# A change to a kernel

A Trainium2 kernel in Tile. Each change is traced through the code before it is run; then its result is given, and at the end why.

## The inputs

From the reference program:

~~~python
D_MODEL = 1024
BATCH = 1
SEQ = 512
DEPTH = 1
CHUNK = 64
Q_BLOCK = 128
SB_HEADS = 8
SB_HEAD_DIM = 64
SB_WIDTH = SB_HEADS * SB_HEAD_DIM
HG_HEADS = 4
HG_HEAD_DIM = 128
HG_WIDTH = HG_HEADS * HG_HEAD_DIM
N_BRANCH = 2
D_FF = 4 * D_MODEL
IN_COLS = 3 * SB_WIDTH + 4 * HG_WIDTH + N_BRANCH * D_MODEL
EPS = 1e-6
DEPTH_2 = 2
GRID_W = 64
CTX_LEN = 256
N_MIXERS = 2
N_A = (DEPTH_2 + 1) // 2
N_B = DEPTH_2 // 2
MLA_HEADS = 8
QK_NOPE = 128
QK_ROPE = 64
V_DIM = 128
QK_DIM = QK_NOPE + QK_ROPE
Q_LORA = 384
KV_LORA = 256
ROPE_THETA = 10000.0
GM_CHUNK = 128
GM_GROUPS = 8
GM_HALF = 2 * D_MODEL
GM_GROUP_DIM = GM_HALF // GM_GROUPS
FFN_HIDDEN = 4 * D_MODEL
N_MOD = 6
_drawn_inputs = setup_inputs
def setup_inputs(seed=0):
    out = dict(first_inputs(seed))
    for name, value in second_inputs(seed + 1).items():
        if name != "x":
            out[name + "_2"] = value
    return out
def setup_inputs(seed=0):
    import zlib
    import numpy as np
    out = dict(_drawn_inputs(seed))
    spreads = {}
    factors = {'b_gate': 6.064,
     'lb_logits': 2.766,
     'hg_norm_g': 3.349,
     'ctx_2': 4.913,
     'norm_mix_g_2': 3.259,
     'mla_q_a_norm_2': 8.0,
     'mla_kv_a_norm_2': 8.0,
     'mla_q_norm_2': 8.0,
     'mla_k_norm_2': 8.0,
     'gm_ln_g_2': 5.454,
     'gm_ln_b_2': 24.207,
     'gm_bs_2': 5.698,
     'norm_ffn_g_2': 4.561}
    for name, (base, spread) in spreads.items():
        noise = np.random.default_rng([zlib.crc32(name.encode()), seed]).standard_normal(out[name].shape)
        drawn = base * np.exp(spread * noise) if base else spread * noise
        out[name] = __import__('jax').numpy.asarray(drawn.astype(out[name].dtype))
    for name, factor in factors.items():
        out[name] = (out[name] * factor).astype(out[name].dtype)
    return out
~~~

## The kernel

This version passes the check below. Parts that the changes do not touch are left out, as marked.

~~~python
from contextlib import ExitStack, contextmanager
import numpy as np
import concourse.bass as bass
import concourse.tile as tile
from concourse import mybir
F32 = mybir.dt.float32
F32R = mybir.dt.float32r
BF16 = mybir.dt.bfloat16
U32 = mybir.dt.uint32
I32 = mybir.dt.int32
AF = mybir.ActivationFunctionType
ALU = mybir.AluOpType
AX = mybir.AxisListType
PSUM = bass.MemoryType.PSUM
T = 512
TC = 256
EPS = 1e-6
ORDER = ("S0", "H0", "S1", "S2", "H1", "S3", "H2", "G0", "H3", "G1")
LEVELS = (64, 32, 16, 8, 4, 2, 1)
COLS = (
    ("g1", 8), ("bg", 16), ("lba", 4), ("lbb", 4), ("hgg", 4), ("g2", 8), ("gf", 8),
    ("ab0", 48), ("ab1", 48), ("nm0", 8), ("nm1", 8), ("nf0", 8), ("nf1", 8),
    ("qan", 3), ("kvan", 2), ("qnn", 1), ("qnp", 1), ("knn", 1), ("knp", 1), ("lng", 16), ("lnb", 16),
)
COL = {}
_at = 0
for _n, _w in COLS:
    COL[_n] = _at
    _at += _w
NCOL = _at
class Kernel:
    def __init__(self, ctx, tc, aps, tap=None):
        self.ctx, self.tc, self.nc, self.a = ctx, tc, tc.nc, aps
        self.tap = tap or (lambda *x: None)
    def S(self, n=T, dt=F32, name="t"):
        return self.sp.tile([128, n], dt, tag="s", name=name)
    def F(self, n=T, dt=F32, name="f", tag="f"):
        return self.fp.tile([128, n], dt, tag=tag, name=name, bufs=self.tags.get(tag))
    def P(self, name="ps"):
        return self.pp.tile([128, 512], F32, tag="ps", name=name)
    def O(self, name="po"):
        return self.pp.tile([128, 512], F32, tag="po", name=name)
    def Q(self, name="pq", tag="pq"):
        return self.pq.tile([128, 512], F32, tag=tag, name=name, bufs=self.banks[tag])
    @contextmanager
    def phase(self, name, banks, **tags):
        tc = self.tc
        with tc.tile_pool(name=f"f{name}", bufs=1, reuse_waits="tile") as self.fp, ExitStack() as es:
            self.tags, self.banks = tags, banks
            self.pq = es.enter_context(tc.tile_pool(name=f"q{name}", bufs=1, space=PSUM, reuse_waits="tile"))
            yield
    def col(self, name, i=0):
        c = COL[name] + i
        return self.cols[:, c:c + 1]
    def tt(self, out, a, b, op, eng=None):
        (eng or self.nc.vector).tensor_tensor(out=out, in0=a, in1=b, op=op)
    def stt(self, out, a, s, b, op0, op1, eng=None):
        (eng or self.nc.vector).scalar_tensor_tensor(out=out, in0=a, scalar=s, in1=b, op0=op0, op1=op1)
    def act(self, out, x, func, scale=1.0, bias=0.0, **k):
        self.nc.scalar.activation(out=out, in_=x, func=func, scale=scale, bias=bias, **k)
    def split_into(self, hi, lo, x, gain=None):
        nc = self.nc
        if gain is None:
            nc.scalar.copy(hi, x)
            self.tt(lo, x, hi.bitcast(F32), ALU.subtract)
        else:
            self.act(hi, x, AF.Copy, scale=gain)
            self.stt(lo, x, gain, hi.bitcast(F32), ALU.mult, ALU.subtract)
    def split(self, x, gain=None, n=T, tag=None):
        if tag is None:
            hi, lo = self.S(n, F32R, "hi"), self.S(n, F32R, "lo")
        else:
            hi, lo = self.F(n, F32R, "hi", tag), self.F(n, F32R, "lo", tag)
        self.split_into(hi, lo, x, gain)
        return hi, lo
    def wload(self, src):
        n = src.shape[-1]
        raw = self.wp.tile([128, 1024], F32, tag="wr", name="wr")[:, :n]
        self.last_load = self.nc.sync.dma_start(raw, src)
        hi = self.wp.tile([128, 1024], F32R, tag="wh", name="wh")[:, :n]
        lo = self.wp.tile([128, 1024], F32R, tag="wl", name="wl")[:, :n]
        self.split_into(hi, lo, raw)
        return hi, lo
    def wsplit(self, w, k, c=128):
        hi, lo = w
        return [(hi[:, i * c:(i + 1) * c], lo[:, i * c:(i + 1) * c]) for i in range(k)]
    def mm3(self, out, ls, rs, start=True, stop=True):
        n = len(ls)
        for i, ((lh, ll), (rh, rl)) in enumerate(zip(ls, rs)):
            self.nc.tensor.matmul(out, lh, rh, start=start and i == 0, stop=False)
            self.nc.tensor.matmul(out, lh, rl, start=False, stop=False)
            self.nc.tensor.matmul(out, ll, rh, start=False, stop=stop and i == n - 1)
    def mm(self, out, l, r, start=True, stop=True):
        self.nc.tensor.matmul(out, l, r, start=start, stop=stop)
    def recip(self, out, x):
        self.nc.vector.reciprocal(out=out, in_=x)
    class Sum:
        def __init__(self, k, n=T):
            self.k, self.n, self.acc = k, n, None
        def add(self, x, gain=1.0):
            k = self.k
            sq = k.S(self.n, name="sq")
            k.act(sq, x, AF.Square, scale=gain)
            if self.acc is None:
                self.acc = sq
            else:
                k.tt(self.acc, self.acc, sq, ALU.add)
    def small(self, n=8, dt=F32, name="c"):
        return self.cp.tile([128, 16], dt, tag="c", name=name)[:, :n]
    def sums(self, acc, n=T, bank=None):
        ps = (bank or self.P)()
        for t in range(n // 128):
            self.mm(ps[:, 2 * t:2 * t + 2], acc[:, 128 * t:128 * t + 128], self.ones[:, 0:2])
        return ps[:, :n // 64]
    def rsqrt(self, out, x, d):
        v = self.nc.vector
        a = self.small(16, name="ra")[:, :x.shape[1]]
        b = self.small(16, name="rb")[:, :x.shape[1]]
        v.tensor_scalar(out=a, in0=x, scalar1=1.0 / d, scalar2=EPS, op0=ALU.mult, op1=ALU.add)
        v.tensor_scalar(out=out.bitcast(I32), in0=a.bitcast(I32), scalar1=-0.5, scalar2=1597463007.0, op0=ALU.mult,
                        op1=ALU.add)
        for _ in range(3):
            self.tt(b, out, out, ALU.mult)
            self.stt(b, b, -0.5, a, ALU.mult, ALU.mult)
            self.stt(out, b, 1.5, out, ALU.add, ALU.mult)
    def spread(self, c, n=T, bank=None):
        k = n // 128
        d = self.S(n, name="diag")
        self.tt(d.rearrange("p (k c) -> p k c", c=128), self.ident[:, None, :].to_broadcast([128, k, 128]),
                c.rearrange("p (k two) -> p k two", two=2)[:, :, 0:1].to_broadcast([128, k, 128]), ALU.mult)
        ps = (bank or self.P)()
        self.mm(ps[:, :n], self.ones, d)
        return ps[:, :n]
    def rstd(self, acc, d, n=T, bank=None):
        c = self.small()[:, :n // 64]
        self.rsqrt(c, self.sums(acc, n, bank), d)
        return self.spread(c, n, bank)
    def mod_gain(self, norm, m, which):
        o = self.kp.tile([128, 8], F32, tag=f"mg{self.uid}", name="mg")
        self.uid += 1
        sc = m[:, 8 * which:8 * which + 8]
        c = COL[norm]
        self.stt(o, sc, 1.0, self.cols[:, c:c + 8], ALU.add, ALU.mult)
        return o
    def modulated(self, xs, r, gains, shifts, n=T, tags=None):
        out = []
        for k in range(8):
            t = self.S(n, name="mod")
            self.stt(t, xs[k], gains[:, k:k + 1], r, ALU.mult, ALU.mult)
            hi, lo = ((self.S(n, F32R, "hl") if tags is None else self.F(n, F32R, "hl", tags[(2 * k + i) % len(tags)]))
                      for i in range(2))
            self.act(hi, t, AF.Identity, bias=shifts[:, k:k + 1])
            self.stt(lo, t, shifts[:, k:k + 1], hi.bitcast(F32), ALU.add, ALU.subtract)
            out.append((hi, lo))
        return out
    def ada_begin(self):
        nc, a = self.nc, self.a
        self.sc = []
        for i in range(2):
            t = self.F(1024, F32, "silu", "silu")
            nc.sync.dma_start(t, a["cc"][i:i + 1, :].to_broadcast([128, 1024]))
            for j in range(2):
                v = t[:, j * 512:(j + 1) * 512]
                s = self.S(name="sg")
                self.act(s, v, AF.Sigmoid)
                self.tt(v, v, s, ALU.mult)
            self.sc.append(t)
    def ada(self, layer, lo, hi):
        nc = self.nc
        for n in range(lo, hi):
            w = self.wp.tile([128, 1024], F32, tag="wr", name="ada")
            nc.sync.dma_start(w, self.a["ada"][layer, n])
            outs = [(self.m[layer], self.sc[0])]
            if layer == 0 and n < 16:
                outs.append((self.m[2], self.sc[1]))
            for m, s in outs:
                d = self.F(1024, BF16, "adaj", "adaj")
                nc.vector.scalar_tensor_tensor(out=d, in0=w, scalar=1.0, in1=s, op0=ALU.mult, op1=ALU.mult,
                                               accum_out=m[:, n:n + 1])
        c = COL[f"ab{layer}"]
        for m in ([self.m[0]] if layer == 0 else [self.m[1]]):
            self.tt(m[:, lo:hi], m[:, lo:hi], self.cols[:, c + lo:c + hi], ALU.add)
        if layer == 0 and lo < 16:
            h = min(hi, 16)
            self.tt(self.m[2][:, lo:h], self.m[2][:, lo:h], self.cols[:, c + lo:c + h], ALU.add)
    def mlp(self, w1, w2, xs, add, scale=None, extra=None, final=None):
        step = [0]
        def ff1(g):
            r = []
            for j in range(8):
                w = self.wload(w1[g * 8 + j])
                ps = self.O() if j % 2 else self.P()
                self.mm3(ps, self.wsplit(w, 8), xs)
                t = self.F(name="relu", tag="relu")
                if scale is None:
                    self.nc.vector.tensor_scalar(out=t, in0=ps, scalar1=0.0, scalar2=None, op0=ALU.max)
                else:
                    self.stt(t, ps, 0.0, scale(), ALU.max, ALU.mult)
                self.act(t, t, AF.Square)
                r.append(self.split(t, tag="f"))
                if extra:
                    extra(step[0])
                    step[0] += 1
            return r
        def ff2(g, acts):
            for m in range(8):
                w = self.wload(w2[g * 8 + m])
                ps = self.Q()
                self.mm3(ps, self.wsplit(w, 8), acts)
                add(m, ps, g == 3)
                if extra:
                    extra(step[0])
                    step[0] += 1
        acts = ff1(0)
        for g in range(4):
            nx = ff1(g + 1) if g < 3 else None
            ff2(g, acts)
            acts = nx
    def run(self):
        nc, tc, ctx, a = self.nc, self.tc, self.ctx, self.a
        self.uid = 0
        self.kp = kp = ctx.enter_context(tc.tile_pool(name="const", bufs=1))
        self.wp = ctx.enter_context(tc.tile_pool(name="w", bufs=3))
        self.sp = ctx.enter_context(tc.tile_pool(name="s", bufs=30))
        self.cp = ctx.enter_context(tc.tile_pool(name="c", bufs=12))
        self.dp = ctx.enter_context(tc.tile_pool(name="d", bufs=1, space=bass.MemoryType.DRAM))
        self.pp = ctx.enter_context(tc.tile_pool(name="ps", bufs=2, space=PSUM))
        self.cols = kp.tile([128, NCOL], F32, tag="cols", name="cols")
        nc.sync.dma_start(self.cols, a["cols"])
        self.ones = kp.tile([128, 128], F32, tag="ones", name="ones")
        nc.vector.memset(self.ones, 1.0)
        self.eps = kp.tile([128, 1], F32, tag="eps", name="eps")
        nc.vector.memset(self.eps, EPS)
        self.ident = kp.tile([128, 128], F32, tag="ident", name="ident")
        nc.sync.dma_start(self.ident, a["ident"])
        self.m = m0, m1, mc = [kp.tile([128, 48], F32, tag=f"m{i}", name="m") for i in range(3)]
        with self.phase("a", dict(wT=3, o=1), xs=16, qv=8, sb=7, hg=16, hm=3, gate=4, lb=1):
            self.mixer_one()
        with self.phase("b", dict(pq=4), f=34, relu=3, silu=2, adaj=2):
            self.mlp_one()
        with self.phase("c", dict(pl=2, pc=1, o=1), cs=2, ckv0=4, ckv1=4, v=16, qz=4, qn=5, k0=8, k1=6, kp0=4, kp1=2, pt=4,
                        pr=4, sm=4, rq=2):
            self.mla(m0, mc)
        with self.phase("d", dict(pq=4), f=34, relu=3, silu=2, adaj=2):
            self.mla_out(m0)
            self.tap("x2", self.x)
            self.modulated_mlp(0, m0)
        self.tap("x3", self.x)
        with self.phase("e", dict(pq=4), f=38, big=3, st=4, mv=4, rv=4, b=2):
            self.gmlp(m1)
        self.tap("x4", self.x)
        with self.phase("f", dict(pq=4), f=40, relu=4):
            self.modulated_mlp(1, m1)
    def mlp_one(self):
        nc, a, h = self.nc, self.a, self.x
        xs = [self.split(h[m], self.col("g2", m)) for m in range(8)]
        self.tap("h", h)
        ssq, r2 = self.ss, []
        def scale():
            if not r2:
                r = self.S(name="rstd")
                nc.scalar.copy(r, self.rstd(ssq.acc, 1024))
                r2.append(r)
            return r2[0]
        self.ada_begin()
        s1, s2 = self.Sum(self), self.Sum(self)
        def add(m, ps, last):
            self.tt(h[m], h[m], ps, ALU.add)
            if last:
                s1.add(h[m])
                s2.add(h[m], self.col("gf", m))
        def extra(i):
            if 4 <= i < 52:
                self.ada(0, i - 4, i - 3)
        self.mlp(a["ff1"], a["ff2"], xs, add, scale, extra)
        self.tap("h2", h)
        c1, c2 = self.small(), self.small()
        p2 = self.sums(s2.acc)
        self.rsqrt(c1, self.sums(s1.acc), 1024)
        self.tt(c2, c1, p2, ALU.mult)
        self.tt(c2, c2, c1, ALU.mult)
        c3 = self.small()
        self.rsqrt(c3, c2, 1024)
        self.tt(c3, c3, c1, ALU.mult)
        self.h, self.c1, self.c2 = h, c1, c3
    def mixer_one(self):
        nc, tc, a = self.nc, self.tc, self.a
        xs, ssq = [], self.Sum(self)
        for k in range(8):
            x = self.S(name="x")
            nc.sync.dma_start(x, a["xT"][k])
            xs.append(self.split(x, self.col("g1", k), tag="xs"))
            ssq.add(x)
        state = {}
        def norm():
            if not state:
                state["r"] = self.S(name="rstd")
                nc.scalar.copy(state["r"], self.rstd(ssq.acc, 1024))
            return state["r"]
        def feat(m, name="u", tag="f"):
            w = self.wload(a["w_in"][m])
            ps = self.P()
            self.mm3(ps, self.wsplit(w, 8), xs)
            t = self.F(name=name, tag=tag)
            self.tt(t, ps, norm(), ALU.mult)
            return t
        qz = [self.F(T, F32R, "qz", "qv") for _ in range(4)]
        vz = [self.F(T, F32R, "vz", "qv") for _ in range(4)]
        for i in range(4):
            nc.gpsimd.memset((qz[i][64:128] if i < 2 else qz[i][0:64]).bitcast(F32), 0.0)
            o = 64 if i < 2 else 0
            nc.gpsimd.memset(vz[i].rearrange("p (t c) -> p t c", c=128)[:, :, o:o + 64].bitcast(F32), 0.0)
        osb, ohg, part, merged = [], [], [], []
        self.hgrn_begin()
        def gated(b, m, o, w, tag):
            t = feat(28 + 8 * b + m, "gate", tag)
            self.act(t, t, AF.Sigmoid, bias=self.col("bg", 8 * b + m))
            ps = self.Q("pg", "wT")
            self.mm3(ps, self.wsplit(self.wload(a[w][m]), 4), o)
            self.tt(t, t, ps, ALU.mult)
            return t
# ... lines 322 to 338 left out
        self.x, self.ss = [], self.Sum(self)
# ... lines 340 to 408 left out
        small = self.F(16, name="small", tag="lb")
# ... lines 410 to 421 left out
    def hgrn(self, h, f, iv, q, g):
# ... lines 423 to 430 left out
        self.act(k, f, AF.Sigmoid, scale=-1.0)
# ... lines 432 to 441 left out
        f2 = self.S(name="f2")
# ... lines 443 to 474 left out
        for l in range(8):
            ps = self.O("sc")
            if l < 7:
                w = LEVELS[l]
                x = self.F(name="x", tag="hg")
                B = lambda y: y.rearrange("p (c t) -> p c t", t=2 * w)
                ref = B(b)[:, :, w - 1:w].to_broadcast([128, T // (2 * w), w])
                self.tt(B(x)[:, :, 0:w], ref, B(b)[:, :, 0:w], ALU.subtract, nc.gpsimd)
                self.tt(B(x)[:, :, w:], B(b)[:, :, w:], ref, ALU.subtract, nc.gpsimd)
                self.act(x, x, AF.Exp)
                self.tt(B(x)[:, :, 0:w], B(x)[:, :, 0:w], B(k)[:, :, 0:w], ALU.mult)
                self.tt(B(x)[:, :, w:], B(x)[:, :, w:], B(q)[:, :, w:], ALU.mult)
                ls = rs = x
            else:
                ls, rs = k, q
            for j in range(4):
                c = slice(128 * j, 128 * j + 128)
                self.mm(ps[:, c], ls[:, c], rs[:, c])
            nc.vector.copy_predicated(C3(sT), masks[l], C3(ps))
        o = self.O("o")
        for j in range(4):
            c = slice(128 * j, 128 * j + 128)
            self.mm(o[:, c], v[j], sT[:, c], stop=j == 0)
            if j:
                self.mm(o[:, c], st[:, 128 * j - 128:128 * j], qe[:, c], start=False)
        self.tap(f"ohr{h}", [o])
        ss = self.Sum(self)
        ss.add(o)
        oo = self.S(name="oo")
        self.act(oo, o, AF.Copy, scale=self.col("hgg", h))
        self.tt(oo, oo, self.rstd(ss.acc, 128, bank=self.O), ALU.mult)
        self.tt(oo, oo, g, ALU.mult)
        self.tap(f"ohg{h}", [oo])
        return oo
    def residual(self, m, ps, gate):
        self.stt(self.x[m], ps, gate, self.x[m], ALU.mult, ALU.add)
    def modulated_mlp(self, layer, m):
        nc, a = self.nc, self.a
        r = self.rstd(self.ss.acc, 1024)
        xs = self.modulated(self.x, r, self.mod_gain(f"nf{layer}", m, 4), m[:, 24:32])
        self.ss = self.Sum(self)
        if layer == 0:
            self.ada_begin()
        def add(i, ps, last):
            self.residual(i, ps, m[:, 40 + i:41 + i])
            if last:
                if layer == 0:
                    self.ss.add(self.x[i])
                else:
                    nc.sync.dma_start(a["out"][i], self.x[i])
        def extra(i):
            if layer == 0 and 4 <= i < 52:
                self.ada(1, i - 4, i - 3)
        self.mlp(a["f1"][layer], a["f2"][layer], xs, add, None, extra)
    def mla(self, m, mc):
        nc, a = self.nc, self.a
        gs = self.mod_gain("nm0", m, 1)
        gh = self.kp.tile([128, 8], F32, tag="gh", name="gh")
        self.tt(gh, gs, self.cols[:, COL["gf"]:COL["gf"] + 8], ALU.mult)
        r = self.spread(self.c2)
        xs = self.modulated(self.h, r, gh, m[:, 0:8], tags=["pt"] * 4 + ["k0"] * 8 + ["kp0"] * 4)
        r = self.spread(self.c1)
        self.saved = self.dp.tile([8, 128, T], F32, tag="saved", name="saved")
        for k in range(8):
            self.stt(self.h[k], self.h[k], self.col("gf", k), r, ALU.mult, ALU.mult)
            nc.sync.dma_start(self.saved[k], self.h[k])
        self.tap("y1", self.h)
# ... lines 542 to 545 left out
        sel = self.kp.tile([128, 8], F32, tag="sel", name="sel")
        nc.sync.dma_start(sel, a["sel"])
        swap = [(i + 16) % 32 for i in range(32)]
        def rope(x):
            s = self.S(name="rot")
            nc.vector.stream_shuffle(s, x, swap)
            self.tt(s, s, sin, ALU.mult, nc.gpsimd)
            self.tt(x, x, cos, ALU.mult)
            self.tt(x, x, s, ALU.add)
        cq, ss = [], self.Sum(self)
        for i in range(3):
            w = self.wload(a["wq_a"][i])
            ps = self.P()
            self.mm3(ps, self.wsplit(w, 8), xs)
            ss.add(ps)
            cq.append(self.split(ps, self.col("qan", i)))
        rcq = self.kp.tile([128, 8], F32, tag="rcq", name="rcq")
        self.rsqrt(rcq, self.sums(ss.acc), 384)
        rb = rcq.rearrange("p (t two) -> p t two", two=2)[:, :, 0:1].to_broadcast([128, 4, 2])
        NS = (T, TC)
        def keys(xs, z):
            n = NS[z]
            raw, ss = [], self.Sum(self, n)
            for i in range(2):
                w = self.wload(a["wkv_a"][i])
                ps = self.P()
                self.mm3(ps[:, :n], self.wsplit(w, 8), xs)
                ss.add(ps[:, :n])
                t = self.S(n, name="ckv")
                self.act(t, ps[:, :n], AF.Copy, scale=self.col("kvan", i))
                raw.append(t)
            w = self.wload(a["wkv_a"][2])
            ps = self.P()
            self.mm3(ps[:, :n], self.wsplit(w, 8), xs)
            pe, pe2 = self.F(n, name="pe", tag=f"pe{z}"), self.F(n, name="pe2", tag=f"pz{z}")
            self.act(pe2, ps[:, :n], AF.Square)
            self.act(pe, ps[:, :n], AF.Copy, scale=self.col("knp"))
            r = self.rstd(ss.acc, 256, n)
            c = []
            for i in range(2):
                self.tt(raw[i], raw[i], r, ALU.mult)
                c.append(self.split(raw[i], n=n, tag=f"ckv{z}"))
            if z == 0:
# ... lines 589 to 605 left out
        H = lambda x: x.rearrange("p (h c) -> p h c", h=2)
        def prepare(p):
# ... lines 608 to 635 left out
            I = self.ident[:, None, :]
# ... lines 637 to 706 left out
        def attend(vs, kn, kpe, qn, q4, rq):
            for h in range(2):
                o = self.Q("o", "o")
                for half in range(2):
# ... lines 711 to 738 left out
                    for j in range(0, 6, 2):
                        ps = self.O(name="pT")
                        for b in range(2):
                            for i in range(2):
                                at = 256 * b + 128 * i
                                nc.tensor.transpose(ps[:, at:at + 128],
                                                    probs[i][:, 128 * (j + b):128 * (j + b) + 128], self.ident)
                        pt = self.split(ps, tag="pt")
                        c = slice(128 * h, 128 * h + 128)
                        for b in range(2):
                            v = vs[j + b]
                            self.mm3(o[:, 256 * half:256 * half + 256], [(v[0][:, c], v[1][:, c])],
                                     [(H(pt[0])[:, b], H(pt[1])[:, b])], start=j + b == 0, stop=j + b == 5)
                self.tap(f"om{len(self.o)}", [o])
                r = self.S(name="o")
                nc.scalar.copy(r, o)
                self.o.append(r)
        now = prepare(0)
        for p in range(4):
            nxt = prepare(p + 1) if p < 3 else None
            attend(*now)
            now = nxt
    def mla_out(self, m):
        nc = self.nc
        o = [self.split(x, tag="f") for x in self.o]
        self.ss, self.x = self.Sum(self), []
        for i in range(8):
            w = self.wload(self.a["wo"][i])
            ps = self.P()
            self.mm3(ps, self.wsplit(w, 8), o)
            x = self.S(name="x")
            nc.sync.dma_start(x, self.saved[i])
            self.x.append(x)
            self.residual(i, ps, m[:, 16 + i:17 + i])
            self.ss.add(x)
    def gmlp(self, m):
        nc, a = self.nc, self.a
        r = self.rstd(self.ss.acc, 1024)
        xs = self.modulated(self.x, r, self.mod_gain("nm1", m, 1), m[:, 0:8])
        ws = self.F(1024, name="ws", tag="big")
        nc.sync.dma_start(ws, a["gws"])
        bs = self.F(1024, name="bs", tag="big")
        nc.sync.dma_start(bs, a["gbs"].to_broadcast([128, 1024]))
        rs = self.F(1024, name="rs", tag="big")
        for i in range(2):
            ps = self.P()
            self.mm(ps, self.ones, ws[:, 512 * i:512 * i + 512])
            nc.scalar.copy(rs[:, 512 * i:512 * i + 512], ps)
        v = [[None] * 4 for _ in range(4)]
        st = [self.F(24, name="st", tag="st") for t in range(4)]
        for n in range(4):
            ps = [self.Q() for _ in range(4)]
            for kp in range(4):
                hi, lo = self.wload(a["gw_v"][n, kp])
                for t in range(4):
                    for i in range(2):
                        xh, xl = xs[2 * kp + i]
                        c = slice(128 * t, 128 * t + 128)
                        self.mm3(ps[t], [(xh[:, c], xl[:, c])],
                                 [(hi[:, 512 * i:512 * i + 512], lo[:, 512 * i:512 * i + 512])],
                                 start=kp == 0 and i == 0, stop=kp == 3 and i == 1)
            for t in range(4):
                v[t][n] = self.F(name="v")
                self.act(v[t][n], ps[t], AF.Gelu)
                nc.vector.bn_stats(out=st[t][:, 6 * n:6 * n + 6], in_=v[t][n])
        for t in range(4):
            mv = self.F(2, name="mv", tag="mv")
            nc.vector.bn_aggr(out=mv, in_=st[t])
            s = self.F(2, name="rv", tag="rv")
            self.rsqrt(s[:, 0:1], mv[:, 1:2], 1)
            for n in range(4):
                nc.vector.tensor_scalar(out=v[t][n], in0=v[t][n], scalar1=mv[:, 0:1], scalar2=s[:, 0:1],
                                        op0=ALU.subtract, op1=ALU.mult)
        um = []
        for c in range(16):
            w = self.wload(a["gw_u"][c])
            ps = self.P()
            self.mm3(ps, self.wsplit(w, 8), xs)
            u = self.S(name="gu")
            self.act(u, ps, AF.Gelu)
            g = c // 2
            gs = slice(128 * g, 128 * g + 128)
            pm = self.Q()
            for t in range(4):
                self.mm(pm[:, 128 * t:128 * t + 128], v[t][c // 4][:, 128 * (c % 4):128 * (c % 4) + 128], ws[:, gs])
            b = self.F(128, name="b", tag="b")
            self.stt(b, rs[:, gs], self.col("lnb", c), bs[:, gs], ALU.mult, ALU.add)
            t = self.S(name="mx")
            t3, p3 = (y.rearrange("p (n q) -> p n q", q=128) for y in (t, pm))
            self.stt(t3, p3, self.col("lng", c), b[:, None, :].to_broadcast([128, 4, 128]), ALU.mult, ALU.add)
            self.tt(u, u, t, ALU.mult)
            self.tap(f"um{c}", [u])
            um.append(self.split(u, tag="f"))
        self.ss = self.Sum(self)
        for i in range(8):
            ps = self.P()
            for g in range(2):
                w = self.wload(a["gw_o"][i, g])
                self.mm3(ps, self.wsplit(w, 8), um[8 * g:8 * g + 8], start=g == 0, stop=g == 1)
            self.residual(i, ps, m[:, 16 + i:17 + i])
            self.ss.add(self.x[i])
def _stat(w):
    k, m = w.shape
    return w.reshape(k // 128, 128, m // 128, 128).transpose(2, 1, 0, 3).reshape(m // 128, 128, k)
def _mov(w):
    k, n = w.shape
    return w.reshape(k // 256, 2, 128, n // 512, 512).transpose(3, 0, 2, 1, 4).reshape(n // 512, k // 256, 128, 1024)
def _down(w):
    return w.reshape(4, 8, 128, 8, 128).transpose(0, 3, 2, 1, 4).reshape(32, 128, 1024)
def _rope():
    half = 32
    inv = (np.float32(10000.0) ** (-np.arange(0, half, 2, dtype=np.float32) / np.float32(half))).astype(np.float32)
    row = np.repeat(np.arange(T // 64, dtype=np.float32), 64)
    col = np.tile(np.arange(64, dtype=np.float32), T // 64)
    ar, ac = row[:, None] * inv, col[:, None] * inv
    ang = np.concatenate([ar, ar, ac, ac], axis=1)
    sign = np.where((np.arange(64) // 16) % 2 == 0, -1.0, 1.0).astype(np.float32)
    return np.tile(np.cos(ang).T, (2, 1)), np.tile((np.sin(ang) * sign).T, (2, 1))
def layout(i):
    d = {}
    d["xT"] = i["x"][0].T.reshape(8, 128, T)
    d["ctxT"] = i["ctx_2"][0].T.reshape(8, 128, TC)
    d["w_in"] = _stat(i["w_in"][0])
    d["w_osb"], d["w_ohg"], d["w_out"] = (_stat(i[n][0]) for n in ("w_o_sb", "w_o_hg", "w_out"))
    d["ff1"], d["ff2"] = _stat(i["w_ff1"][0]), _down(i["w_ff2"][0])
    d["cc"] = np.stack([i["c_2"][0], i["c_ctx_2"]])
    d["ada"] = i["ada_w_2"].transpose(0, 2, 1).reshape(2, 48, 128, 1024)
# ... lines 866 to 886 left out
    vec = dict(g1=i["norm1_g"][0], bg=i["b_gate"][0], lba=lb[0], lbb=lb[1], hgg=i["hg_norm_g"][0],
# ... lines 888 to 890 left out
               qnn=qn[:128], qnp=np.tile(qn[128:], 2), knn=kn[:128], knp=np.tile(kn[128:], 2),
# ... lines 892 to 895 left out
    lo = np.arange(128) < 64
# ... lines 897 to 902 left out
def kernel(**inputs):
# ... lines 904 to 907 left out
    aps = {n[3:]: nc.dram_tensor(n, x.shape, mybir.dt.from_np(x.dtype), kind="ExternalInput").ap()
           for n, x in arrays.items()}
    aps["out"] = nc.dram_tensor("out_T", (8, 128, T), F32, kind="ExternalOutput").ap()
# ... lines 911 to 916 left out
~~~

## The check

Each version is built for the chip and then run in the instruction-level simulator with its race detector on. The run must end, and the outputs must be finite and agree with the reference within bounds. A version can fail by a data race, a semaphore race, a deadlock, NaN or inf, wrong values, a read of memory that it has not written, or a refusal by the build. The simulator fills memory that was never written with NaN and refuses most reads of bytes that still belong to an earlier tile. Tile gives a tile its slot at its first write; tiles of one tag take their slots in the order in which the code first writes them, while other ready work may be reordered; a deadlock over slots is found when the kernel is built. The race detector takes semaphore waits and drains, with what follows from them, as order. Queue order serves between TensorE's matmuls and transposes, except in the row-tile case below; on another engine it does not order a compute instruction's write after an earlier compute instruction's read, whatever the distance. It also counts as data races, when nothing orders them, two engines on one PSUM bank and 32-partition quadrant, reads included; two matmuls from different row tiles of one tiling mode into one bank and quadrant; and two Pool instructions in which different Q7 cores both read or both write the same 16 partitions, the cores being counted from each operand's start partition. A wait on an engine's compute instruction covers its earlier compute instructions. Most reads of SBUF or PSUM bytes last written under another tensor's name are refused, padding included.

## Change 1, to the kernel above

~~~diff
--- before.py
+++ after.py
@@ -16,6 +16,7 @@
 TC = 256
 EPS = 1e-6
 ORDER = ("S0", "H0", "S1", "S2", "H1", "S3", "H2", "G0", "H3", "G1")
+HALF = (slice(0, TC), slice(TC, T))
 LEVELS = (64, 32, 16, 8, 4, 2, 1)
 COLS = (
     ("g1", 8), ("bg", 16), ("lba", 4), ("lbb", 4), ("hgg", 4), ("g2", 8), ("gf", 8),
@@ -28,6 +29,8 @@
     COL[_n] = _at
     _at += _w
 NCOL = _at
+def cut(rs, c):
+    return [(h[:, c], l[:, c]) for h, l in rs]
 class Kernel:
     def __init__(self, ctx, tc, aps, tap=None):
         self.ctx, self.tc, self.nc, self.a = ctx, tc, tc.nc, aps
@@ -73,14 +76,24 @@
             hi, lo = self.F(n, F32R, "hi", tag), self.F(n, F32R, "lo", tag)
         self.split_into(hi, lo, x, gain)
         return hi, lo
-    def wload(self, src):
+    def wraw(self, src):
         n = src.shape[-1]
         raw = self.wp.tile([128, 1024], F32, tag="wr", name="wr")[:, :n]
         self.last_load = self.nc.sync.dma_start(raw, src)
+        return raw
+    def wload(self, src):
+        n = src.shape[-1]
+        raw = self.wraw(src)
         hi = self.wp.tile([128, 1024], F32R, tag="wh", name="wh")[:, :n]
         lo = self.wp.tile([128, 1024], F32R, tag="wl", name="wl")[:, :n]
         self.split_into(hi, lo, raw)
         return hi, lo
+    def wkeep(self, src):
+        raw, out = self.wraw(src), []
+        for i in range(2):
+            w = self.split(raw[:, 512 * i:512 * i + 512], tag="f")
+            out += self.wsplit(w, 4)
+        return out
     def wsplit(self, w, k, c=128):
         hi, lo = w
         return [(hi[:, i * c:(i + 1) * c], lo[:, i * c:(i + 1) * c]) for i in range(k)]
@@ -97,14 +110,14 @@
     class Sum:
         def __init__(self, k, n=T):
             self.k, self.n, self.acc = k, n, None
-        def add(self, x, gain=1.0):
+        def add(self, x, gain=1.0, c=slice(None)):
             k = self.k
             sq = k.S(self.n, name="sq")
-            k.act(sq, x, AF.Square, scale=gain)
+            k.act(sq[:, c], x[:, c], AF.Square, scale=gain)
             if self.acc is None:
                 self.acc = sq
             else:
-                k.tt(self.acc, self.acc, sq, ALU.add)
+                k.tt(self.acc[:, c], self.acc[:, c], sq[:, c], ALU.add)
     def small(self, n=8, dt=F32, name="c"):
         return self.cp.tile([128, 16], dt, tag="c", name=name)[:, :n]
     def sums(self, acc, n=T, bank=None):
@@ -115,10 +128,12 @@
     def rsqrt(self, out, x, d):
         v = self.nc.vector
         a = self.small(16, name="ra")[:, :x.shape[1]]
-        b = self.small(16, name="rb")[:, :x.shape[1]]
         v.tensor_scalar(out=a, in0=x, scalar1=1.0 / d, scalar2=EPS, op0=ALU.mult, op1=ALU.add)
-        v.tensor_scalar(out=out.bitcast(I32), in0=a.bitcast(I32), scalar1=-0.5, scalar2=1597463007.0, op0=ALU.mult,
-                        op1=ALU.add)
+        self.newton(out, a)
+    def newton(self, out, a):
+        b = self.small(16, name="rb")[:, :a.shape[1]]
+        self.nc.vector.tensor_scalar(out=out.bitcast(I32), in0=a.bitcast(I32), scalar1=-0.5, scalar2=1597463007.0,
+                                     op0=ALU.mult, op1=ALU.add)
         for _ in range(3):
             self.tt(b, out, out, ALU.mult)
             self.stt(b, b, -0.5, a, ALU.mult, ALU.mult)
@@ -142,6 +157,41 @@
         c = COL[norm]
         self.stt(o, sc, 1.0, self.cols[:, c:c + 8], ALU.add, ALU.mult)
         return o
+    def first(self, ps, ws, xs):
+        for c in HALF:
+            for p, w in zip(ps, ws):
+                self.mm3(p[:, c], w, cut(xs, c))
+    def down(self, srcs, rs, bank, add, done, whole=4):
+        for m in range(whole):
+            ps = bank()
+            for i, src in enumerate(srcs[m]):
+                self.mm3(ps, self.wsplit(self.wload(src), 8), rs[8 * i:8 * i + 8], i == 0, i == len(srcs[m]) - 1)
+            add(m, ps, slice(0, T))
+        kept = {}
+        for z, c in enumerate(HALF):
+            for m in range(whole, 8):
+                ps = bank()[:, :TC]
+                for i, src in enumerate(srcs[m]):
+                    if z == 0:
+                        kept[m, i] = self.wkeep(src)
+                    self.mm3(ps, kept[m, i], cut(rs[8 * i:8 * i + 8], c), i == 0, i == len(srcs[m]) - 1)
+                add(m, ps, c)
+            done(z)
+    def renorm(self, norm, m, which, layer=0):
+        self.xs = [(self.S(T, F32R, "hl"), self.S(T, F32R, "hl")) for _ in range(8)]
+        gains, shifts = self.mod_gain(norm, m, which + 1), m[:, 8 * which:8 * which + 8]
+        def done(z):
+            r = self.rstd(self.ss.acc[:, HALF[z]], 1024, TC)
+            self.modulate(self.xs, self.x, r, gains, shifts, HALF[z])
+        return done
+    def modulate(self, out, xs, r, gains, shifts, c):
+        n = c.stop - c.start
+        for k in range(8):
+            t = self.S(n, name="mod")
+            self.stt(t, xs[k][:, c], gains[:, k:k + 1], r, ALU.mult, ALU.mult)
+            hi, lo = (x[:, c] for x in out[k])
+            self.act(hi, t, AF.Identity, bias=shifts[:, k:k + 1])
+            self.stt(lo, t, shifts[:, k:k + 1], hi.bitcast(F32), ALU.add, ALU.subtract)
     def modulated(self, xs, r, gains, shifts, n=T, tags=None):
         out = []
         for k in range(8):
@@ -183,14 +233,25 @@
         if layer == 0 and lo < 16:
             h = min(hi, 16)
             self.tt(self.m[2][:, lo:h], self.m[2][:, lo:h], self.cols[:, c + lo:c + h], ALU.add)
-    def mlp(self, w1, w2, xs, add, scale=None, extra=None, final=None):
+    def mlp(self, w1, w2, xs, add, scale=None, extra=None, done=None):
         step = [0]
+        def tick():
+            if extra:
+                extra(step[0])
+                step[0] += 1
         def ff1(g):
             r = []
             for j in range(8):
-                w = self.wload(w1[g * 8 + j])
-                ps = self.O() if j % 2 else self.P()
-                self.mm3(ps, self.wsplit(w, 8), xs)
+                if g == 0 and done:
+                    if j == 0:
+                        ps3 = [self.P(), self.O(), self.P()]
+                        self.first(ps3, [self.wsplit(self.wload(w1[i]), 8) for i in range(3)], xs)
+                if g == 0 and done and j < 3:
+                    ps = ps3[j]
+                else:
+                    w = self.wload(w1[g * 8 + j])
+                    ps = self.O() if j % 2 else self.P()
+                    self.mm3(ps, self.wsplit(w, 8), xs)
                 t = self.F(name="relu", tag="relu")
                 if scale is None:
                     self.nc.vector.tensor_scalar(out=t, in0=ps, scalar1=0.0, scalar2=None, op0=ALU.max)
@@ -198,19 +259,19 @@
                     self.stt(t, ps, 0.0, scale(), ALU.max, ALU.mult)
                 self.act(t, t, AF.Square)
                 r.append(self.split(t, tag="f"))
-                if extra:
-                    extra(step[0])
-                    step[0] += 1
+                tick()
             return r
         def ff2(g, acts):
+            if g == 3 and done:
+                self.down([[w2[g * 8 + m]] for m in range(8)], acts, self.Q,
+                          lambda m, ps, c: add(m, ps, c, True), done)
+                return
             for m in range(8):
                 w = self.wload(w2[g * 8 + m])
                 ps = self.Q()
                 self.mm3(ps, self.wsplit(w, 8), acts)
-                add(m, ps, g == 3)
-                if extra:
-                    extra(step[0])
-                    step[0] += 1
+                add(m, ps, slice(0, T), g == 3)
+                tick()
         acts = ff1(0)
         for g in range(4):
             nx = ff1(g + 1) if g < 3 else None
@@ -264,25 +325,33 @@
             return r2[0]
         self.ada_begin()
         s1, s2 = self.Sum(self), self.Sum(self)
-        def add(m, ps, last):
-            self.tt(h[m], h[m], ps, ALU.add)
+        m0 = self.m[0]
+        def add(m, ps, c, last):
+            self.tt(h[m][:, c], h[m][:, c], ps, ALU.add)
             if last:
-                s1.add(h[m])
-                s2.add(h[m], self.col("gf", m))
+                s1.add(h[m], c=c)
+                s2.add(h[m], self.col("gf", m), c=c)
         def extra(i):
             if 4 <= i < 52:
                 self.ada(0, i - 4, i - 3)
-        self.mlp(a["ff1"], a["ff2"], xs, add, scale, extra)
+        self.c1 = self.kp.tile([128, 8], F32, tag="c1", name="c1")
+        gs = self.kp.tile([128, 8], F32, tag="gh", name="gh")
+        def done(z):
+            if z == 0:
+                self.xs = [(self.S(T, F32R, "hl"), self.S(T, F32R, "hl")) for _ in range(8)]
+                self.tt(gs, self.mod_gain("nm0", m0, 1), self.cols[:, COL["gf"]:COL["gf"] + 8], ALU.mult)
+            c = HALF[z]
+            a, e = self.small(16), self.small(16)
+            for i, x in enumerate((s1, s2)):
+                self.nc.vector.tensor_scalar(out=a[:, 4 * i:4 * i + 4], in0=self.sums(x.acc[:, c], TC), scalar1=1.0 / 1024,
+                                             scalar2=EPS if i == 0 else None, op0=ALU.mult, **(dict(op1=ALU.add) if i == 0 else {}))
+            self.stt(a[:, 4:8], a[:, 0:4], EPS, a[:, 4:8], ALU.mult, ALU.add)
+            self.newton(e[:, 0:8], a[:, 0:8])
+            self.nc.vector.tensor_copy(out=self.c1[:, 4 * z:4 * z + 4], in_=e[:, 0:4])
+            self.modulate(self.xs, h, self.spread(e[:, 4:8], TC), gs, m0[:, 0:8], c)
+        self.h = h
+        self.mlp(a["ff1"], a["ff2"], xs, add, scale, extra, done)
         self.tap("h2", h)
-        c1, c2 = self.small(), self.small()
-        p2 = self.sums(s2.acc)
-        self.rsqrt(c1, self.sums(s1.acc), 1024)
-        self.tt(c2, c1, p2, ALU.mult)
-        self.tt(c2, c2, c1, ALU.mult)
-        c3 = self.small()
-        self.rsqrt(c3, c2, 1024)
-        self.tt(c3, c3, c1, ALU.mult)
-        self.h, self.c1, self.c2 = h, c1, c3
     def mixer_one(self):
         nc, tc, a = self.nc, self.tc, self.a
         xs, ssq = [], self.Sum(self)
@@ -506,33 +575,33 @@
         self.tt(oo, oo, g, ALU.mult)
         self.tap(f"ohg{h}", [oo])
         return oo
-    def residual(self, m, ps, gate):
-        self.stt(self.x[m], ps, gate, self.x[m], ALU.mult, ALU.add)
+    def residual(self, m, ps, gate, c):
+        self.stt(self.x[m][:, c], ps, gate, self.x[m][:, c], ALU.mult, ALU.add)
     def modulated_mlp(self, layer, m):
         nc, a = self.nc, self.a
-        r = self.rstd(self.ss.acc, 1024)
-        xs = self.modulated(self.x, r, self.mod_gain(f"nf{layer}", m, 4), m[:, 24:32])
+        xs = self.xs
         self.ss = self.Sum(self)
         if layer == 0:
             self.ada_begin()
-        def add(i, ps, last):
-            self.residual(i, ps, m[:, 40 + i:41 + i])
+        def add(i, ps, c, last):
+            self.residual(i, ps, m[:, 40 + i:41 + i], c)
             if last:
                 if layer == 0:
-                    self.ss.add(self.x[i])
+                    self.ss.add(self.x[i], c=c)
                 else:
                     nc.sync.dma_start(a["out"][i], self.x[i])
         def extra(i):
             if layer == 0 and 4 <= i < 52:
                 self.ada(1, i - 4, i - 3)
-        self.mlp(a["f1"][layer], a["f2"][layer], xs, add, None, extra)
+        state = []
+        def done(z):
+            if not state:
+                state.append(self.renorm("nm1", self.m[1], 0))
+            state[0](z)
+        self.mlp(a["f1"][layer], a["f2"][layer], xs, add, None, extra, done if layer == 0 else None)
     def mla(self, m, mc):
         nc, a = self.nc, self.a
-        gs = self.mod_gain("nm0", m, 1)
-        gh = self.kp.tile([128, 8], F32, tag="gh", name="gh")
-        self.tt(gh, gs, self.cols[:, COL["gf"]:COL["gf"] + 8], ALU.mult)
-        r = self.spread(self.c2)
-        xs = self.modulated(self.h, r, gh, m[:, 0:8], tags=["pt"] * 4 + ["k0"] * 8 + ["kp0"] * 4)
+        xs = self.xs
         r = self.spread(self.c1)
         self.saved = self.dp.tile([8, 128, T], F32, tag="saved", name="saved")
         for k in range(8):
@@ -553,10 +622,10 @@
             self.tt(x, x, cos, ALU.mult)
             self.tt(x, x, s, ALU.add)
         cq, ss = [], self.Sum(self)
+        pq = [self.P(), self.O(), self.P()]
+        self.first(pq, [self.wsplit(self.wload(a["wq_a"][i]), 8) for i in range(3)], xs)
         for i in range(3):
-            w = self.wload(a["wq_a"][i])
-            ps = self.P()
-            self.mm3(ps, self.wsplit(w, 8), xs)
+            ps = pq[i]
             ss.add(ps)
             cq.append(self.split(ps, self.col("qan", i)))
         rcq = self.kp.tile([128, 8], F32, tag="rcq", name="rcq")
@@ -763,18 +832,16 @@
         o = [self.split(x, tag="f") for x in self.o]
         self.ss, self.x = self.Sum(self), []
         for i in range(8):
-            w = self.wload(self.a["wo"][i])
-            ps = self.P()
-            self.mm3(ps, self.wsplit(w, 8), o)
             x = self.S(name="x")
             nc.sync.dma_start(x, self.saved[i])
             self.x.append(x)
-            self.residual(i, ps, m[:, 16 + i:17 + i])
-            self.ss.add(x)
+        def add(i, ps, c):
+            self.residual(i, ps, m[:, 16 + i:17 + i], c)
+            self.ss.add(self.x[i], c=c)
+        self.down([[self.a["wo"][i]] for i in range(8)], o, self.P, add, self.renorm("nf0", m, 3))
     def gmlp(self, m):
         nc, a = self.nc, self.a
-        r = self.rstd(self.ss.acc, 1024)
-        xs = self.modulated(self.x, r, self.mod_gain("nm1", m, 1), m[:, 0:8])
+        xs = self.xs
         ws = self.F(1024, name="ws", tag="big")
         nc.sync.dma_start(ws, a["gws"])
         bs = self.F(1024, name="bs", tag="big")
@@ -788,9 +855,13 @@
         st = [self.F(24, name="st", tag="st") for t in range(4)]
         for n in range(4):
             ps = [self.Q() for _ in range(4)]
-            for kp in range(4):
-                hi, lo = self.wload(a["gw_v"][n, kp])
-                for t in range(4):
+            wv = {}
+            for kp, ts in (((0, (0, 1)), (1, (0, 1)), (2, (0, 1)), (0, (2, 3)), (1, (2, 3)), (2, (2, 3)), (3, range(4))) if n == 0
+                           else [(kp, range(4)) for kp in range(4)]):
+                if kp not in wv:
+                    wv[kp] = self.wload(a["gw_v"][n, kp])
+                hi, lo = wv[kp]
+                for t in ts:
                     for i in range(2):
                         xh, xl = xs[2 * kp + i]
                         c = slice(128 * t, 128 * t + 128)
@@ -830,13 +901,10 @@
             self.tap(f"um{c}", [u])
             um.append(self.split(u, tag="f"))
         self.ss = self.Sum(self)
-        for i in range(8):
-            ps = self.P()
-            for g in range(2):
-                w = self.wload(a["gw_o"][i, g])
-                self.mm3(ps, self.wsplit(w, 8), um[8 * g:8 * g + 8], start=g == 0, stop=g == 1)
-            self.residual(i, ps, m[:, 16 + i:17 + i])
-            self.ss.add(self.x[i])
+        def add(i, ps, c):
+            self.residual(i, ps, m[:, 16 + i:17 + i], c)
+            self.ss.add(self.x[i], c=c)
+        self.down([[a["gw_o"][i, g] for g in range(2)] for i in range(8)], um, self.P, add, self.renorm("nf1", m, 3), 7)
 def _stat(w):
     k, m = w.shape
     return w.reshape(k // 128, 128, m // 128, 128).transpose(2, 1, 0, 3).reshape(m // 128, 128, k)
~~~

### Trace

1. Hunks in order.
   - `HALF` and `cut` give column halves 0:256 and 256:512.
   - `wraw`/`wkeep`: `wkeep` takes one `wr` tile and four tag `f` tiles.
   - `Sum.add` gets a column slice. `rsqrt` is split into `rsqrt` and `newton` (tag `c`).
   - `first` runs three outputs over two halves. `down` runs whole rows, then halves, with weights kept in tag `f`.
   - `renorm`/`modulate` allocate 16 tag `s` tiles and fill them by halves.
   - `mlp`: when `done` is set, the first three rows use `ps3 = [self.P(), self.O(), self.P()]`; group 3 goes through `down` without ticks.
   - `mlp_one`: a new `done`, with const tags `c1` and `gh`. `residual` takes `c`.
   - `mla`: `xs` comes from `self.xs`; `pq` takes P, O, P. `mla_out` and `gmlp` use `down`. `gmlp` reorders its `kp` loop.

2. Is `Sum.acc` read where it was never written? `self.acc = sq` keeps the first square. In every `down` call m=0 has `slice(0, T)`, so all 512 columns are written first. The rows done by halves touch `sq[:, c]` only and add into `acc[:, c]`. Each reader finds its bytes written under the right name.

3. Is the adaptive modulation complete when `done(0)` uses it? Ticks run ff1(0) 0-7, ff1(1) 8-15, ff2(0) 16-23, ff1(2) 24-31, ff2(1) 32-39, ff1(3) 40-47, ff2(2) 48-55. `extra` needs 4 to 51, and group 3 no longer ticks. Step 51 falls in ff2(2), before `down`, so `mod_gain("nm0", m0, 1)` and `m0[:, 0:8]` read finished columns. The same holds for m1 in phase d, because `renorm("nm1", ...)` is called inside `done`.

4. Is the merged norm arithmetic right? Old: c1 = 1/sqrt(A) with A = mean1+eps, and c3 = c1/sqrt(M2/A + eps) = 1/sqrt(M2 + eps*A). New: `a[:, 4:8] = a[:, 0:4]*EPS + M2`, then `newton` over 8 columns. These are equal. `sums(..., TC)` returns 256//64 = 4 columns, so `c1[:, 4*z:4*z+4]` fills 0:4 and 4:8, the layout that `spread(self.c1)` expects. The operands hold: one PSUM input per VectorE op, and `hi` is bitcast from a slice as in `wload`.

5. Does tag `s` (30) hold in phase b's `done(0)`? Live are h 8, two accumulators and 16 new `hl`, which makes 26, plus one `mod` and one `diag` for 28, and a square or two in the next half. The old 16 `xs` are last read by ff1(3), before `down`. It fits. In `mla`, xs 16 + cq 6 + accumulator, square, two raw tiles and `diag` is about 27. The context part lies in left-out lines and is not judged.

6. Tag `f` in phase b (34) and d (34): `acts` holds 16 tiles. `kept` holds rows 4 to 7, each two splits of two tiles, 16 in all. The sum is 32, so it fits. In `mla_out`, `o` has 16 and `kept` 16, again 32.

7. Tag `ps` has `bufs=2`. What does ff1(0) in `mlp_one` need? `done` is passed, so `g == 0 and done` is true at j=0. `self.first(ps3, ...)` writes ps3[0] (P), ps3[1] (O) and ps3[2] (P) with matmuls. Both `ps` slots are now taken. The next traced line for j=0 is `self.stt(t, ps, 0.0, scale(), ALU.max, ALU.mult)`. `scale()` finds `r2` empty and calls `self.rstd(ssq.acc, 1024)` with no bank, so `sums` takes a third P tile, and `spread` a fourth.

8. Can that third P tile get a slot? It needs ps3[0] or ps3[2] released. ps3[0] is last read by the j=0 `stt`, whose in1 is `r`, copied from `spread`, which needs the `sums` tile first. ps3[2] is last read by the j=2 `stt`, which uses the same `r`. Could `sums` be written before ps3[2]? Tiles of one tag are first written in code order, and `first` precedes `scale()`. The cycle is closed: sums → slot → stt → r → sums.

9. Did the old code escape this? It took one P for j=0, then `sums` in the second slot. `rsqrt` read that and released it, `spread` took it, and the ScalarE copy released it before the `stt`. Two slots sufficed; three rows at once remove the spare one. Does an earlier call fill `r2`? `scale` is used only inside `mlp`'s ff1, and `r2` starts as `[]`. Nothing earlier does it.

10. The other users of `first`: in phase d `scale` is None, so the `tensor_scalar` calls drain ps3 without a P tile. In `mla`, `ss.add(ps)` and `split(ps, ...)` read `pq` before `self.sums(ss.acc)` asks for a P. Neither holds a cycle.

11. Tag `f` in `gmlp` (38): `um` has 16 splits, 32 tiles. `down(..., 7)` keeps row 7 with two sources, each four tiles, so 8 in all. The total is 40. All of `um` is still needed by the z=1 pass, which follows the z=0 matmuls that need the last two kept tiles. Those two wait on slots that are freed only afterwards. That is a second slot cycle, in phase e.

12. The `gmlp` reorder: `wv` keeps kp 0, 1, 2 in three `wh`/`wl` slots, and kp 3 comes after their last use at t=3. Each t has its own bank, with start at kp=0 and stop at kp=3. This is in order.

13. Two slot cycles follow from printed lines. The first met is in phase b: two `ps` slots held by ps3 while `rstd` asks for a third, whatever the schedule. Slot cycles are found at build time. The forecast is a deadlock.

Verdict before the run: it deadlocks (chance of passing: 2 in 100).

### Result

The version deadlocked.

~~~text
DeadlockException: Deadlock detected!
Tile ps_4195 (needed by I-4196, InstMatmult from kernel.py::107) is waiting for a slot of tag 'ps' (without tag= or offset=, a tile's tag is its name) of pool 'ps' (bufs=2); all of that tag's slots are held by ps_4027, ps_4029.
Tile po_4328 (needed by I-4329, InstMatmult from kernel.py::103) is waiting for a slot of tag 'po' (without tag= or offset=, a tile's tag is its name) of pool 'ps' (bufs=2); all of that tag's slots are held by po_4028, po_4244.
Tile wh_4416 (needed by I-4418, InstTensorCopy from kernel.py::67) is waiting for a slot of tag 'wh' (without tag= or offset=, a tile's tag is its name) of pool 'w' (bufs=3); all of that tag's slots are held by wh_4278, wh_4324, wh_4370.
Tile ada_4544 (needed by I-4545, InstDMACopy from kernel.py::222) is waiting for a slot of tag 'wr' of pool 'w' (bufs=3); all of that tag's slots are held by wr_4414, wr_4460, wr_4506.
If the tiles on a line above must be live at the same time, raise bufs= for their tag or give some of them another tag.
  line 979, in kernel: with tile.TileContext(nc, schedule_with_timeline_sim=True) as tc, ExitStack() as ctx:
~~~

## Trying a fix

Steps 7 and 8 found it: `ps_4195` is the `sums` tile, held off by `ps_4027` and `ps_4029`, `ps3`'s P tiles. A repair needs another bank; `Q`, idle there, keeps `first` intact. Step 11's cycle needs 40 `f` slots against 38.

~~~diff
--- before.py
+++ after.py
@@ -308,5 +308,5 @@
             self.modulated_mlp(0, m0)
         self.tap("x3", self.x)
-        with self.phase("e", dict(pq=4), f=38, big=3, st=4, mv=4, rv=4, b=2):
+        with self.phase("e", dict(pq=4), f=40, big=3, st=4, mv=4, rv=4, b=2):
             self.gmlp(m1)
         self.tap("x4", self.x)
@@ -321,5 +321,5 @@
             if not r2:
                 r = self.S(name="rstd")
-                nc.scalar.copy(r, self.rstd(ssq.acc, 1024))
+                nc.scalar.copy(r, self.rstd(ssq.acc, 1024, bank=self.Q))
                 r2.append(r)
             return r2[0]
~~~

With `sums` and `spread` in `pq`, whose four slots are free until `ff2`, `r` no longer waits on `ps3`. Phase e's 32 `um` tiles and 8 kept tiles fit 40 slots exactly, for 4 KiB more per partition; the printed pools leave room for that. The remaining risk is tag `s` in `mla`, where left-out context lines now share 30 slots with `xs`. Chance of passing: 83 in 100.

The patched version passed the check.

The run confirms that no slot cycle is left in the check; the patched version was not run on a chip. Moving `rstd` to `Q` removes the reported cycle and keeps `first`; the two more `f` slots in phase e are for the separate cycle of step 11. No run made that move with `f=38`, so the need for 40 rests on the count. Another bank was not the only possible repair: by the slot rule, a call of `scale()` before `first` would let `sums` and `spread` leave the `ps` slots before `ps3` takes them, though no run tested it. The stated risk over tag `s` in `mla`, which rests on left-out lines, caused no failure. `bank=self.O` would likely also serve, since `ps3` holds one `po` slot.

## Why change 1 failed

The rule, from the message and the check's text, is that a tag's slot must be free before a further tile's first write, and slots go in code order. So the cycle holds on every schedule. Before the change one row at a time left `sums` the second slot. The `po`, `wh` and `wr` lines follow: later rows and `ada` loads queue behind tiles that no stalled reader frees.

On a chip. The build stops while the instructions are being ordered, so no program exists and nothing reaches a chip.

The trace in hindsight. Steps 7 and 8 decided it, and the message bears them out.

Step 5's count of 8 `h` tiles under tag `s` rests on left-out lines of `mixer_one`. The second cycle, in step 11, recounts correctly, but the message does not name it and no run showed it: the patched version raised `f` before phase e could be reached with 38 slots. The passing run also met the code of steps 3, 4, 6 and 12 without complaint from the check.

To carry over. When a change holds several tiles of one tag before reading them out, look for anything that those readers need, such as the lazily computed `scale()`, that itself asks for a tile of that tag, and count slots at that point. Where weights are kept across passes, add them to the activations live under the same tag, at each call.
